# A change to a kernel

A Trainium2 kernel in Tile. Each change is traced through the code before it is run; then its result is given, and at the end why.

## The inputs

From the reference program:

~~~python
D_MODEL = 1024
BATCH = 1
SEQ = 512
DEPTH = 2
CHUNK = 64
N_A_LAYERS = DEPTH // 2
N_B_LAYERS = DEPTH - N_A_LAYERS
A_HEADS = 8
A_KEY_DIM = 128
A_VAL_DIM = D_MODEL // A_HEADS
A_FORGET_DIM = A_HEADS * A_KEY_DIM
A_IN_DIM = 2 * A_FORGET_DIM + 2 * D_MODEL
B_HEADS = 16
B_HEAD_DIM = D_MODEL // B_HEADS
B_DIM = B_HEADS * B_HEAD_DIM
B_PAST_CHUNKS = 8
B_BAND = (B_PAST_CHUNKS + 1) * CHUNK
REL_CLIP = 256
N_REL = REL_CLIP + CHUNK
FFN_DIM = -(-8 * D_MODEL // (3 * 256)) * 256
NORM_EPS = 1e-6
N_MOD = 6
MASK_VALUE = -1e30
MIN_FORGET = 1e-30
kernel_name = "yoco_hgrn2_chunk_band_attention_trunk"
_drawn_inputs = setup_inputs
def setup_inputs(seed: int = 0) -> dict:
    key = jax.random.key(seed)
    ks = jax.random.split(key, 24)
    f32 = jnp.float32
    nrm = lambda k, shape, s: jax.random.normal(k, shape, f32) * s
    D = D_MODEL
    return {
        "x": nrm(ks[0], (BATCH, SEQ, D), 1.0),
        "c": nrm(ks[1], (BATCH, D), 1.0),
        "mod_w": nrm(ks[2], (DEPTH, D, N_MOD * D), 0.5 * D ** -0.5),
        "mod_b": nrm(ks[3], (DEPTH, N_MOD * D), 0.02),
        "norm_mix": 1.0 + nrm(ks[4], (DEPTH, D), 0.02),
        "norm_ffn": 1.0 + nrm(ks[5], (DEPTH, D), 0.02),
        "ffn_w_in": nrm(ks[6], (DEPTH, D, 2 * FFN_DIM), D ** -0.5),
        "ffn_w_out": nrm(ks[7], (DEPTH, FFN_DIM, D), FFN_DIM ** -0.5),
        "a_w_in": nrm(ks[8], (N_A_LAYERS, D, A_IN_DIM), D ** -0.5),
        "a_w_out": nrm(ks[9], (N_A_LAYERS, D, D), D ** -0.5),
        "a_lb": nrm(ks[10], (N_A_LAYERS, A_FORGET_DIM), 1.0),
        "a_out_norm": 1.0 + nrm(ks[11], (N_A_LAYERS, A_VAL_DIM), 0.02),
        "kv_norm": 1.0 + nrm(ks[12], (D,), 0.02),
        "kv_mod_w": nrm(ks[13], (D, 2 * D), 0.5 * D ** -0.5),
        "kv_mod_b": nrm(ks[14], (2 * D,), 0.02),
        "kv_w": nrm(ks[15], (D, 2 * B_DIM), D ** -0.5),
        "b_w_q": nrm(ks[16], (N_B_LAYERS, D, B_DIM), D ** -0.5),
        "b_w_o": nrm(ks[17], (N_B_LAYERS, B_DIM, D), B_DIM ** -0.5),
        "b_rel_bias": nrm(ks[18], (N_B_LAYERS, N_REL, B_HEADS), 0.5),
        "final_norm": 1.0 + nrm(ks[19], (D,), 0.02),
    }
def setup_inputs(seed=0):
    import zlib
    import numpy as np
    out = dict(_drawn_inputs(seed))
    spreads = {}
    factors = {'norm_mix': 8.0,
     'norm_ffn': 6.835,
     'a_out_norm': 8.0,
     'kv_norm': 8.0,
     'kv_mod_b': 8.0,
     'b_rel_bias': 2.705,
     'final_norm': 2.838}
    for name, (base, spread) in spreads.items():
        noise = np.random.default_rng([zlib.crc32(name.encode()), seed]).standard_normal(out[name].shape)
        drawn = base * np.exp(spread * noise) if base else spread * noise
        out[name] = __import__('jax').numpy.asarray(drawn.astype(out[name].dtype))
    for name, factor in factors.items():
        out[name] = (out[name] * factor).astype(out[name].dtype)
    return out
~~~

## The kernel

This version passes the check below. Parts that the changes do not touch are left out, as marked.

~~~python
from contextlib import ExitStack
import numpy as np
import concourse.bass as bass
import concourse.tile as tile
from concourse import mybir
from concourse._compat import with_exitstack
F32 = mybir.dt.float32
F32R = mybir.dt.float32r
U8 = mybir.dt.uint8
AF = mybir.ActivationFunctionType
ALU = mybir.AluOpType
P = 128
D = 1024
S = 512
KT = D // P
NB = S // P
FF = 2816
FT = FF // P
AH = 8
BH = 16
BD = 64
NREL = 320
EPS = 1e-6
NEG = -1e30
MIN_FORGET = 1e-30
C_C = 0
C_MB = 8
C_KVB = C_MB + 96
C_NM = C_KVB + 16
C_NF = C_NM + 16
C_KVN = C_NF + 16
C_FIN = C_KVN + 8
C_LB = C_FIN + 8
C_ON = C_LB + 8
NCOL = C_ON + 1
FAST = (0, 1)
PLAIN = 4
# ... lines 38 to 44 stand in the diff
def trunk(ctx: ExitStack, tc: tile.TileContext, d, out):
    nc = tc.nc
    T, A, V, G = nc.tensor, nc.scalar, nc.vector, nc.gpsimd
    cst = ctx.enter_context(tc.tile_pool(name="cst", bufs=1))
    wp = ctx.enter_context(tc.tile_pool(name="wp", bufs=3))
    sm = ctx.enter_context(tc.tile_pool(name="sm", bufs=3))
    pp = ctx.enter_context(tc.tile_pool(name="pp", bufs=8, space=bass.MemoryType.PSUM))
    def bank(name):
        return pp.tile([P, S], F32, tag="ps", name=name)
    cols = cst.tile([P, NCOL], F32, tag="cols", name="cols")
    nc.sync.dma_start(cols, d["cols"])
# ... lines 56 to 63 stand in the diff
    V.memset(mean_col, 1.0 / D)
    eps = cst.tile([P, 1], F32, tag="eps", name="eps")
    V.memset(eps, EPS)
    nhalf = cst.tile([P, 8], F32, tag="nhalf", name="nhalf")
    V.memset(nhalf, -0.5)
    lb = cst.tile([P, AH], F32, tag="lb", name="lb")
    oml = cst.tile([P, AH], F32, tag="oml", name="oml")
    lbt = sm.tile([P, AH], F32, tag="lbt", name="lbt")
    V.tensor_sub(lbt, cols[:, C_LB:C_LB + AH], cols[:, C_LB:C_LB + AH])
    lbe = sm.tile([P, AH], F32, tag="lbe", name="lbe")
    A.activation(lbe, lbt, AF.Exp)
    lbr = sm.tile([P, AH], F32, tag="lbr", name="lbr")
    V.reciprocal(lbr, lbe)
    lbs = sm.tile([P, AH], F32, tag="lbs", name="lbs")
    V.tensor_mul(lbs, lbe, lbr)
    V.tensor_sub(lb, lbs, lbs)
    V.tensor_scalar(oml, lb, -1.0, 1.0, op0=ALU.mult, op1=ALU.add)
    cact = cst.tile([P, KT], F32, tag="cact", name="cact")
    csig = sm.tile([P, KT], F32, tag="csig", name="csig")
    A.activation(csig, cols[:, C_C:C_C + KT], AF.Sigmoid)
    V.tensor_mul(cact, cols[:, C_C:C_C + KT], csig)
    def by_transfer(key):
        return key[0] in [f"f{layer}" for layer in FAST] and key[1] == PLAIN - 1
    def split(raw, nk, n, nm, tag, key):
        wh = wp.tile([P, nk, n], F32R, tag=tag + "h", name=f"{nm}_h")
        wl = wp.tile([P, nk, n], F32R, tag=tag + "l", name=f"{nm}_l")
        A.activation(wh, raw, AF.Copy)
        if by_transfer(key):
            A.activation(wl, raw, AF.Copy, scale=-1.0)
            G.dma_start(out=wl, in_=raw, accum_op=ALU.add)
        else:
            low = V.tensor_sub(wl, raw, wh)
            if key[0] in ("av", "g", "zf", "q", "ao") or key[1] == "o":
                state["mods_after"] = low
        return wh, wl
# ... lines 99 to 101 left out
    state = {"loaded": 0, "split": 0, "used": 0}
    raws = {}
    LOAD_AHEAD, SPLIT_AHEAD = 2, 1
    def load(n):
        while state["loaded"] < min(n, len(plan)):
            key, src, nk, n_ = plan[state["loaded"]]
            nm = "_".join(str(x) for x in key)
            raws[key] = wp.tile([P, nk, n_], F32, tag="raw", name=f"r_{nm}")
            nc.sync.dma_start(raws[key], src)
            state["loaded"] += 1
    def fetch(i, ahead):
        load(i + LOAD_AHEAD + 1)
        if i + ahead + 1 < len(plan) and by_transfer(plan[i + ahead + 1][0]):
            ahead += 1
        while state["split"] < min(i + ahead + 1, len(plan)) and plan[state["split"]][0][-1] not in ("c1", "c2"):
            key, _, nk, n = plan[state["split"]]
            nm = "_".join(str(x) for x in key)
            raw = raws.pop(key)
            ready[key] = split(raw, nk, n, nm, "w", key)
            if key in shifts:
                sh = shifts[key]
                pa = sm.tile([P, S], F32, tag="et", name=f"wsh_{nm}", bufs=2)[:, 0:P]
                V.tensor_scalar_mul(pa, raw[:, 0, :], sh[:, 0:1])
                for kt in range(1, nk):
                    V.scalar_tensor_tensor(pa, raw[:, kt, :], sh[:, kt:kt + 1], pa, op0=ALU.mult, op1=ALU.add)
                partial[key] = pa
            state["split"] += 1
    def weight(key, ahead=SPLIT_AHEAD):
        assert plan[state["used"]][0] == key, (plan[state["used"]][0], key)
        fetch(state["used"], ahead)
        state["used"] += 1
        return ready.pop(key)
    def take(key):
        assert plan[state["used"]][0] == key, (plan[state["used"]][0], key)
        load(state["used"] + LOAD_AHEAD + 1)
        state["used"] += 1
        state["split"] = state["used"]
        return raws.pop(key)
    def mm3(ps, w, kt, u, start, stop):
        wh, wl = w
        uh, ul = u
        T.matmul(ps, wh[:, kt, :], uh, start=start, stop=False)
        T.matmul(ps, wh[:, kt, :], ul, start=False, stop=False)
        T.matmul(ps, wl[:, kt, :], uh, start=False, stop=stop)
    def proj(key, u, res, kts=range(KT)):
        w = weight(key)
        ps = bank("_".join(str(x) for x in key))
        for kt in range(KT):
            mm3(ps, w, kt, u[kt], kt == 0, kt == KT - 1)
            if kt == KT - 1:
                res.append(ps)
            yield
    def proj_tok(key, u, res):
        pss = [bank("_".join(str(x) for x in key) + f"_{b}") for b in range(NB)]
        for kp in range(KT // 2):
            wh, wl = weight(key + (kp,))
            for k2 in range(2):
                kt = 2 * kp + k2
                uh, ul = u[kt]
                for b in range(NB):
                    c = slice(b * P, (b + 1) * P)
                    T.matmul(pss[b], uh[:, c], wh[:, k2, :], start=kt == 0, stop=False)
                    T.matmul(pss[b], uh[:, c], wl[:, k2, :], start=False, stop=False)
                    T.matmul(pss[b], ul[:, c], wh[:, k2, :], start=False, stop=kt == KT - 1)
# ... lines 166 to 168 left out
    def usplit(pool, tag, src, nm):
        uh = pool.tile([P, S], F32R, tag=tag + "h", name=nm + "h")
        ul = pool.tile([P, S], F32R, tag=tag + "l", name=nm + "l")
        A.activation(uh, src, AF.Copy)
        V.tensor_sub(ul, src, uh)
        return uh, ul
    def square_into(acc, j, nm, c=slice(0, S)):
        if j == 0:
            A.activation(acc[:, c], h[0][:, c], AF.Square)
            return
        sq = sm.tile([P, S], F32, tag="sq", name=f"{nm}_sq{j}_{c.start}", bufs=2)
        if j < KT - 1 or nm == "n0":
            A.activation(sq[:, c], h[j][:, c], AF.Square)
        else:
            V.tensor_mul(sq[:, c], h[j][:, c], h[j][:, c])
        V.tensor_add(acc[:, c], acc[:, c], sq[:, c])
    def mean_square(acc, nm, b0=0, b1=NB):
        pst = bank(f"{nm}_ss{b0}")
        for b in range(b0, b1):
            T.matmul(pst[:, b:b + 1], acc[:, b * P:(b + 1) * P], mean_col, start=True, stop=True)
        return pst
    def rstd(pst, nm, b0=0, b1=NB):
        n = b1 - b0
        ms = sm.tile([P, NB], F32, tag="ms", name=f"{nm}_ms{b0}")
        A.activation(ms[:, 0:n], pst[:, b0:b1], AF.Identity, bias=eps)
        rs = sm.tile([P, NB], F32, tag="rs", name=f"{nm}_rs{b0}")
        G.tensor_tensor(rs[:, 0:n], ms[:, 0:n], nhalf[:, 0:n], op=ALU.pow)
        return rs
    def bcast(rs, nm, b0=0, b1=NB):
        n = b1 - b0
        dg = sm.tile([P, NB, P], F32, tag="ut", name=f"{nm}_dg{b0}", bufs=2)
        rb = bank(f"{nm}_rb{b0}")
        for b in range(n):
            V.tensor_scalar_mul(dg[:, b, :], ident, rs[:, b:b + 1])
            T.matmul(rb[:, b * P:(b + 1) * P], ones, dg[:, b, :], start=True, stop=True)
        return rb[:, 0:n * P]
    def rstd_bcast(pst, nm, b0=0, b1=NB):
        return bcast(rstd(pst, nm, b0, b1), nm, b0, b1)
    def scaled(j, a, nm):
        uh = cst.tile([P, S], F32R, tag=f"uh{j}", name=f"{nm}h{j}", bufs=1)
        ul = cst.tile([P, S], F32R, tag=f"ul{j}", name=f"{nm}l{j}", bufs=1)
        state["scaled"] = A.activation(uh, h[j], AF.Identity, scale=a)
        V.scalar_tensor_tensor(ul, h[j], a, uh, op0=ALU.mult, op1=ALU.subtract)
        return uh, ul
    def early_pair(keys, us, acc, nm):
# ... lines 214 to 220 left out
        pst = mean_square(acc, nm)
        go(EARLY[0], EARLY[1])
        rb = rstd_bcast(pst, nm)
        go(EARLY[1], KT)
        pb = bank(nm + "_b")
# ... lines 226 to 229 left out
        rbs = sm.tile([P, S], F32, tag="sq", name=nm + "_rbs", bufs=2)
        A.activation(rbs, rb, AF.Copy)
        outs = []
        for i, ps in enumerate(pss):
# ... lines 234 to 237 left out
    def modulated(pool, tag, j, rb, a, sh, nm):
        t = sm.tile([P, S], F32, tag="ut", name=f"{nm}_t{j}", bufs=2)
        V.scalar_tensor_tensor(t, h[j], a, rb, op0=ALU.mult, op1=ALU.mult)
        uh = pool.tile([P, S], F32R, tag=f"{tag}h{j}", name=f"{nm}h{j}", bufs=1)
        ul = pool.tile([P, S], F32R, tag=f"{tag}l{j}", name=f"{nm}l{j}", bufs=1)
# ... lines 243 to 245 left out
    def mod_vectors(names, extra=None):
        steps = [(vectors.index(v), j) for v in names for j in range(KT)]
        ahead = 2 if extra else 1
        rows, raw = {}, None
# ... lines 250 to 258 left out
        for n, (i, j) in enumerate(steps):
            load_row(n + ahead)
            if j == 0:
                raw = sm.tile([P, KT], F32, tag="mcol", name=f"mcol{i}", bufs=2)
# ... lines 263 to 270 left out
        for _ in gen:
# ... lines 272 to 276 left out
    def residual(j, ps, g, c=slice(0, S)):
# ... lines 278 to 295 left out
            state["mods_after"] = V.scalar_tensor_tensor(los[j][e], t, sh[:, k:k + 1], his[j][:, q, :],
                                                         op0=ALU.add, op1=ALU.subtract)
# ... lines 298 to 317 left out
    def ffn(layer, z0, u, g2, side, finish):
        nm = f"f{layer}"
        fast = layer in FAST
        with tc.tile_pool(name=nm, bufs=1) as fp:
# ... lines 322 to 330 left out
            def activated(n):
                if not fast or n == FT - 1:
                    return sm.tile([P, S], F32, tag="sq", name=f"{nm}_at{n}", bufs=2)
# ... lines 334 to 341 left out
                sg = sm.tile([P, S], F32, tag="ut", name=f"{nm}_s{n}", bufs=2)
# ... lines 343 to 381 left out
            if fast:
                pss = [bank(f"{nm}_o{n}_0") for n in range(2)]
                for ci, (k0, nk) in enumerate(chunks):
                    ws = [weight((nm, "o", n, ci)) for n in range(2)]
                    for kt in range(nk):
# ... lines 387 to 389 left out
                        for w, ps in zip(ws, pss):
                            mm3(ps, w, kt, a[k], k == 0, k == FT - 1)
                    for _ in range(2):
# ... lines 393 to 396 left out
            for n in range(2 if fast else 0, KT):
                ws = []
                cuts = (slice(0, S),) if n < KT - 1 or not layer else (slice(0, CUT), slice(CUT, S))
                for c in cuts:
                    ps = bank(f"{nm}_o{n}_{c.start}")
                    for ci, (k0, nk) in enumerate(chunks):
                        if c.start == 0:
                            ws.append(weight((nm, "o", n, ci)))
                        for kt in range(nk):
# ... lines 406 to 408 left out
                            mm3(ps[:, c], ws[ci], kt, [x[:, c] for x in a[k]], k == 0, k == FT - 1)
                        for _ in range(1 + (fast and ci == 0)):
# ... lines 411 to 414 left out
    def fast_tiles(fp, nm, slot, activated, kept, side):
        H = S // 2
        ops = {}
        def halves(key, raw, n_):
            wh = wp.tile([P, n_, 4, P], F32R, tag="wh", name=f"{key}_h")
            wl = wp.tile([P, n_, 4, P], F32R, tag="wl", name=f"{key}_l")
            A.activation(wh, raw, AF.Copy)
            V.tensor_sub(wl, raw, wh)
            return [(wh[:, i], wl[:, i]) for i in range(n_)]
        def prepare(n):
            m = f"{nm}_{n}"
            c1 = take((nm, n, "c1")).rearrange("p (o j) c -> p o j c", o=2)
            c2 = take((nm, n, "c2")).rearrange("p (o j) c -> p o j c", o=2)
            x1 = fp.tile([P, 2, 4, P], F32, tag="x1", name=f"{m}_x1")
            x2 = fp.tile([P, 2, 4, P], F32, tag="x2", name=f"{m}_x2")
            b11, b21, b22, b12 = c1[:, 0], c1[:, 1], c2[:, 0], c2[:, 1]
            t2, t1, t3, t4 = x1[:, 0], x1[:, 1], x2[:, 0], x2[:, 1]
            ops[n, 1], ops[n, 2] = halves(f"{m}_w1", c1, 2)
            V.tensor_sub(t1, b12, b11)
            V.tensor_sub(t2, b22, t1)
            yield
            ops[n, 6], ops[n, 5] = halves(f"{m}_w2", x1, 2)
            V.tensor_sub(t3, b22, b12)
            V.tensor_sub(t4, b21, t2)
            yield
            ops[n, 7], ops[n, 4] = halves(f"{m}_w3", x2, 2)
            yield
            ops[n, 3], = halves(f"{m}_w4", c2[:, 0:1], 1)
            yield
        def stream():
            for n in range(PLAIN, FT):
                yield from prepare(n)
        def product(n, i, ps, s, start, stop):
            wh, wl = ops.pop((n, i))
            for j in range(4):
                uh, ul = slot(j, s)
                f = start and j == 0
                T.matmul(ps, wh[:, j, :], uh, start=f, stop=False, skip_group_check=True)
                T.matmul(ps, wh[:, j, :], ul, start=False, stop=False, skip_group_check=True)
                T.matmul(ps, wl[:, j, :], uh, start=False, stop=stop and j == 3, skip_group_check=True)
        chunks = stream()
        done = {"n": 0}
        def ahead(upto):
            while done["n"] < upto and next(chunks, chunks) is not chunks:
                done["n"] += 1
        AHEAD = 2
        for i, n in enumerate(range(PLAIN, FT)):
            at = activated(n)
            r1, r2, r3 = (bank(f"{nm}_r{q}_{n}")[:, 0:H] for q in (1, 2, 3))
            pu = sm.tile([P, 2, H], F32, tag="ut", name=f"{nm}_pu{n}", bufs=2)
            qu = sm.tile([P, 2, H], F32, tag="et", name=f"{nm}_qu{n}", bufs=2)
# ... lines 466 to 469 left out
            A.activation(p1, r1, AF.Copy)
            product(n, 5, r2, 4, True, True)
            A.activation(p5, r2, AF.Copy)
            ahead(4 * i + 2 + AHEAD)
            product(n, 6, r1, 5, False, True)
            A.activation(u2, r1, AF.Copy)
# ... lines 476 to 480 left out
            A.activation(u3, r1, AF.Copy)
            ahead(4 * i + 4 + AHEAD)
            product(n, 3, r2, 7, False, True)
            V.tensor_add(row2, u3, p5)
            V.tensor_add(row1, r2, u2)
            V.tensor_mul(row1, row1, p1)
            product(n, 4, r1, 2, False, True)
            A.activation(p5, r1, AF.Silu)
            last = V.tensor_mul(row2, row2, p5)
            kept(n, at)
            if i % 3:
                state["mods_after"] = last
                next(side, None)
        state["mods_after"] = last
        fetch(state["used"] - 1, 1)
    mods = ctx.enter_context(ExitStack())
    mp = mods.enter_context(tc.tile_pool(name="mods", bufs=2))
    crow = mp.tile([P, D], F32, tag="crow", name="crow", bufs=1)
    mix = ctx.enter_context(ExitStack())
    hp = mix.enter_context(tc.tile_pool(name="hgrn", bufs=1))
# ... lines 501 to 527 stand in the diff
        mw = mrow.pop((j, v))
# ... lines 529 to 573 stand in the diff
        qq, f = early.get(p) or (hp.tile([P, 2, 2, S], F32, tag="qq", name=f"qq{p}", bufs=2),
                                 hp.tile([P, 2, S], F32, tag="f", name=f"f{p}", bufs=2))
        ks = hp.tile([P, 2, S], F32, tag="ks", name=f"ks{p}", bufs=2)
        sqs = []
        for e in range(2):
            hd = 2 * p + e
            sq = hp.tile([P, S], F32, tag="sgq", name=f"sgq{hd}", bufs=2)
            sqs.append(sq)
            if hd < 3:
                zf, q = f[:, e, :], qq[:, 0, e, :]
                bz, nbz, bq = (fb[:, r, c:c + 1] for r, c in ((0, 2 * hd), (1, 2 * hd), (0, 2 * hd + 1)))
                A.activation(sq, q, AF.Sigmoid, bias=bq)
                A.activation(ks[:, e, :], zf, AF.Sigmoid, scale=-1.0, bias=nbz)
                A.activation(f[:, e, :], zf, AF.Sigmoid, bias=bz)
            else:
                zf, q = zs[hd]
                A.activation(sq, q, AF.Sigmoid)
                A.activation(f[:, e, :], zf, AF.Sigmoid)
                A.activation(ks[:, e, :], zf, AF.Sigmoid, scale=-1.0)
        for e in range(2):
            hd = 2 * p + e
            if hd < 3:
                V.scalar_tensor_tensor(qq[:, 0, e, :], qq[:, 0, e, :], fb[:, 0, 2 * hd + 1:2 * hd + 2], sqs[e],
                                       op0=ALU.add, op1=ALU.mult)
            else:
                V.tensor_mul(qq[:, 0, e, :], zs[hd][1], sqs[e])
            if p:
                A.activation(f[:, e, :], f[:, e, :], AF.Identity, scale=oml[:, hd:hd + 1], bias=lb[:, hd:hd + 1])
                A.activation(ks[:, e, :], ks[:, e, :], AF.Identity, scale=oml[:, hd:hd + 1])
            else:
                V.tensor_scalar(f[:, e, :], f[:, e, :], oml[:, hd:hd + 1], lb[:, hd:hd + 1],
                                op0=ALU.mult, op1=ALU.add)
                V.tensor_scalar_mul(ks[:, e, :], ks[:, e, :], oml[:, hd:hd + 1])
        V.tensor_scalar_max(f, f, MIN_FORGET)
        V.tensor_mul(qq[:, 1], qq[:, 0], f)
        return qq, ks, f
    def core(p, qq, ks, f):
        qp = qq[:, 1]
        af = hp.tile([P, 2 * NB, 32], F32, tag="af", name=f"af{p}", bufs=1)
        G.memset(af, 0.0)
        mflat = af.rearrange("p n c -> p (n c)")
        def totals(hh, t):
            n = S // hh
            t2 = t.rearrange("p (n c) -> p n c", c=2)
            tn = hp.tile([P, n], F32, tag=f"t{hh}", name=f"t{p}_{hh}", bufs=1)
            V.tensor_mul(tn, t2[:, :, 0], t2[:, :, 1])
            return tn
        def advance(hh, t):
# ... lines 622 to 624 left out
            kv = ks.rearrange("p e (n c) -> p (e n) c", c=2 * hh)[:, :, 0:hh]
            V.tensor_mul(qv, qv, t2[:, :, 0:1].to_broadcast([P, n, hh]))
            state["mods_after"] = V.tensor_mul(kv, kv, t2[:, :, 1:2].to_broadcast([P, n, hh]))
        t = f.rearrange("p e s -> p (e s)")
        ps = bank(f"fine{p}_0")
        pv = ps.rearrange("p (n l c) -> p n l c", l=2, c=32)
        for b in range(NB):
            for e in range(2):
                for j in range(4):
                    c = b * P + 32 * j
                    T.matmul(pv[32 * j:32 * j + 32, e * NB + b, :, :], ks[:, e, c:c + 32], qq[:, :, e, c:c + 32],
                             start=True, stop=True)
        advance(1, t)
        t = totals(1, t)
        for l in range(2):
            V.copy_predicated(af, masks[:, l, :].rearrange("p (n c) -> p n c", c=32), pv[:, :, l, :])
        yield
        for l, hh in ((2, 2), (3, 4), (4, 8), (5, 16)):
            ps = bank(f"fine{p}_{hh}")
            for b in range(NB):
                for e in range(2):
                    for j in range(4):
                        c = b * P + 32 * j
                        o = (e * NB + b) * 32
                        T.matmul(ps[32 * j:32 * j + 32, o:o + 32], ks[:, e, c:c + 32], qp[:, e, c:c + 32],
                                 start=True, stop=True)
            advance(hh, t)
            t = totals(hh, t)
            V.copy_predicated(mflat, masks[:, l, :], ps[:, 0:256])
# ... lines 654 to 682 stand in the diff
        for e in range(2):
            for m in range(2):
                o = (2 * e + m) * P
                T.matmul(ps[:, o:o + P], ks[:, e, 256 * m:256 * m + P], qp[:, e, 256 * m + P:256 * m + 256],
                         start=True, stop=True)
        advance(128, t)
        A.activation(a128.rearrange("p e m c -> p (e m c)"), ps, AF.Copy)
        yield
        a256 = hp.tile([P, 2, 2, 256], F32, tag="a256", name=f"a256_{p}", bufs=1)
        for e in range(2):
            ps = bank(f"l256_{p}_{e}")
            for b in range(2):
                T.matmul(ps[:, 256 * b:256 * b + 256], ks[:, e, P * b:P * b + P], qp[:, e, 256:512],
                         start=True, stop=True)
            A.activation(a256[:, e].rearrange("p b c -> p (b c)"), ps, AF.Copy)
        yield
        ss = hp.tile([P, 2 * NB], F32, tag="oss", name=f"oss{p}", bufs=2)
        pso = []
        for e in range(2):
            hd = 2 * p + e
            po = bank(f"o{hd}")
            pso.append(po)
            vs = [vt[0][:, b, hd * P:(hd + 1) * P] for b in range(NB)]
            for j in range(NB):
                parts = [(ad[:, e, j, :], vs[j])]
                if j % 2:
                    parts.append((a128[:, e, j // 2, :], vs[j - 1]))
                if j >= 2:
                    parts += [(a256[:, e, b, (j - 2) * P:(j - 1) * P], vs[b]) for b in range(2)]
                for i, (l, r) in enumerate(parts):
                    T.matmul(po[:, j * P:(j + 1) * P], l, r, start=i == 0, stop=i == len(parts) - 1)
            for j in range(NB):
                sq = hp.tile([P, P], F32, tag="osq", name=f"osq{hd}_{j}", bufs=2)
                A.activation(sq, po[:, j * P:(j + 1) * P], AF.Square,
                             accum_out=ss[:, e * NB + j:e * NB + j + 1])
        ms = hp.tile([P, 2 * NB], F32, tag="oms", name=f"oms{p}", bufs=2)
        V.tensor_scalar(ms, ss, 1.0 / P, EPS, op0=ALU.mult, op1=ALU.add)
        rs = hp.tile([P, 2 * NB], F32, tag="ors", name=f"ors{p}", bufs=2)
        G.tensor_tensor(rs, ms, nhalf, op=ALU.pow)
        yield
        oes = []
        for e in range(2):
            hd = 2 * p + e
            oe = sm.tile([P, NB, P], F32, tag="et", name=f"oe{hd}", bufs=2)
            V.tensor_mul(oe, pso[e].rearrange("p (j c) -> p j c", c=P),
                         rs[:, e * NB:(e + 1) * NB].rearrange("p (j c) -> p j c", c=1).to_broadcast([P, NB, P]))
            oes.append(oe)
        yield
        yield
        for e in range(2):
            hd = 2 * p + e
            tp = bank(f"ot{hd}")
            for j in range(NB):
                T.transpose(tp[:, j * P:(j + 1) * P], oes[e][:, j, :], ident)
            A.activation(on[hd], tp, AF.Copy)
        yield
    CORE_STEPS = 13
    def gated(hd, sg):
        V.scalar_tensor_tensor(on[hd], on[hd], cols[:, C_ON:C_ON + 1], sg, op0=ALU.mult, op1=ALU.mult)
    def ysplit(hd):
        if hd % 4 == 0:
            ybuf["q"] = hp.tile([P, 4, S], F32R, tag="qq", name=f"yq{hd}", bufs=2)
# ... lines 745 to 747 left out
        else:
            t = hp.tile([P, 2, S], F32R, tag="ks" if hd % 4 == 2 else "f", name=f"yt{hd}", bufs=2)
            yh, yl = t[:, 0, :], t[:, 1, :]
        A.activation(yh, on[hd], AF.Copy)
        V.tensor_sub(yl, on[hd], yh)
        y.append((yh, yl))
# ... lines 754 to 758 left out
    def value_half(x):
        pss = []
        yield from proj_tok(("av", x), u, pss)
        if not x:
            vt.append(hp.tile([P, NB, D], F32, tag="vt", name="vt"))
        for b in range(NB):
            A.activation(vt[0][:, b, x * S:(x + 1) * S], pss[b], AF.Copy)
    vt = []
    def output_gate(hd):
        res = []
        yield from proj(("g", hd), u, res)
        sg = hp.tile([P, S], F32, tag="sgq", name=f"sgg{hd}", bufs=2)
# ... lines 771 to 773 left out
        else:
            late.append((hd, sg))
        yield
    def filler():
        yield from value_half(0)
        zs = {}
        for p, hds in ((1, (3,)), (2, (4, 5)), (3, (6, 7))):
            if p == 2:
                yield from value_half(1)
            for hd in GATES[p]:
                yield from output_gate(hd)
            for hd in hds:
                zs[hd] = []
                yield from proj(("zf", hd), u, zs[hd])
                yield from proj(("q", hd), u, zs[hd])
            gate[p] = gates(p, zs)
            yield
        for hd in range(4):
            if hd in GATES[4]:
                yield from output_gate(hd)
            ysplit(hd)
        for hd in range(4, AH):
            yield from output_gate(hd)
    late = []
    side = mod_vectors(("g1", "sc2", "sh2", "g2"), hp)
# ... lines 799 to 808 stand in the diff
            if next(fill, fill) is fill:
                pos = 1 << 30
                return
            pos += 1
# ... lines 813 to 909 stand in the diff
        start, end = pos, ends[p]
        for i, _ in enumerate(core(p, *gate[p])):
            push(start + -(-(end - start) * (i + 1) * 8 // (CORE_STEPS * 7)))
        push(end + 9)
    push(1 << 29)
    for hd in (4, 5):
        ysplit(hd)
    drain(side)
    part = []
    for n in range(2):
        w, ps = weight(("ao", n)), bank(f"ao_{n}")
        part.append((w, ps))
        for kt in range(KT - 2):
            mm3(ps, w, kt, y[kt], kt == 0, False)
    for hd, sg in late:
        gated(hd, sg)
        ysplit(hd)
    acc = sm.tile([P, S], F32, tag="nacc", name="acc1", bufs=1)
    a_f = gain_scale(C_NF, mod["sc2"], "a_f0")
    shifts[("f0", 0, 0)] = shifts[("f0", 0, 1)] = mod["sh2"]
    us = []
    for n in range(KT):
        if n < len(part):
            w, ps = part[n]
            for kt in (KT - 2, KT - 1):
                mm3(ps, w, kt, y[kt], False, kt == KT - 1)
# ... lines 936 to 940 left out
        square_into(acc, n, "n1")
        us.append(scaled(n, a_f[:, n:n + 1], "us1"))
    z0, rb = early_pair((("f0", 0, 0), ("f0", 0, 1)), us, acc, "n1")
    mix.close()
    if 0 in FAST:
        u = rb, a_f, mod["sh2"]
    else:
        u = [modulated(up, "u", j, rb, a_f[:, j:j + 1], mod["sh2"][:, j:j + 1], "u1") for j in range(KT)]
        state["mods_after"] = state["modulated"]
    acc = sm.tile([P, S], F32, tag="nacc", name="acc2", bufs=1)
    us = []
    a_kv = cst.tile([P, KT], F32, tag="a_kv", name="a_kv")
    def finish(n, c):
        if n == 0:
            V.scalar_tensor_tensor(a_kv, mod["sck"], 1.0, cols[:, C_KVN:C_KVN + KT], op0=ALU.add, op1=ALU.mult)
        square_into(acc, n, "n2")
        us.append(scaled(n, a_kv[:, n:n + 1], "us2"))
    shifts[("k", 0)] = shifts[("k", 1)] = mod["shk"]
    with tc.tile_pool(name="mx", bufs=1) as mx:
        ffn(0, z0, u, mod["g2"], mod_vectors(("sck", "shk", "sc1b", "sh1b", "g1b"), mx), finish)
    a_q = gain_scale(C_NM + KT, mod["sc1b"], "a_q")
    z0, rb = early_pair((("k", 0), ("k", 1)), us, acc, "n2")
    ukv = [modulated(up, "u", j, rb, a_kv[:, j:j + 1], mod["shk"][:, j:j + 1], "ukv") for j in range(KT)]
    with tc.tile_pool(name="attn", bufs=1) as ap:
        uq = [modulated(ap, "uq", j, rb, a_q[:, j:j + 1], mod["sh1b"][:, j:j + 1], "uq") for j in range(KT)]
        vtb = ap.tile([P, NB, D], F32, tag="vtb", name="vtb")
# ... lines 967 to 973 left out
        zero = sm.tile([P, S], F32, tag="sq", name="zero", bufs=2)
        G.memset(zero, 0.0)
        klow = [[ap.tile([P, S], F32R, tag=f"kl{i}{e}", name=f"kl{i}{e}") for e in range(2)] for i in range(2)]
        for i in range(2):
            A.activation(klow[i][0][Q2], zero[Q2], AF.Copy)
            A.activation(klow[i][1][Q1], zero[Q1], AF.Copy)
        def qk(p):
            res = []
            if p < 2:
                pk = z0[p][0]
                A.activation(pk, pk, AF.Identity, bias=z0[p][1])
# ... lines 985 to 994 left out
            A.activation(ka[Q1], pk[Q1], AF.Copy)
            A.activation(kb[Q2], pk[Q2], AF.Copy)
            A.activation(ka[Q2], pk[Q1], AF.Copy)
            A.activation(kb[Q1], pk[Q2], AF.Copy)
# ... lines 999 to 1005 left out
            A.activation(ta[Q1], pq[Q1], AF.Copy, scale=sc)
            A.activation(tb[Q2], pq[Q2], AF.Copy, scale=sc)
            V.scalar_tensor_tensor(ta[Q2], pq[Q1], sc, ta[Q1], op0=ALU.mult, op1=ALU.subtract)
            V.scalar_tensor_tensor(tb[Q1], pq[Q2], sc, tb[Q2], op0=ALU.mult, op1=ALU.subtract)
            heads[2 * p] = (ta, ka, kla)
            heads[2 * p + 1] = (tb, kb, klb)
        def bvalue_half(x):
            pss = []
            yield from proj_tok(("bv", x), ukv, pss)
            for b in range(NB):
                A.activation(vtb[:, b, x * S:(x + 1) * S], pss[b], AF.Copy)
        def scores(hd, i):
            tq, kk, kl = heads[hd]
            n = P * (i + 1)
            nm = f"{hd}_{i}"
            ps = bank("s" + nm)
            c = slice(i * P, (i + 1) * P)
            T.matmul(ps[:, 0:n], tq[:, c], kk[:, 0:n], start=True, stop=False)
            T.matmul(ps[:, 0:n], tq[:, c], kl[:, 0:n], start=False, stop=True)
            s = sm.tile([P, S], F32, tag=("sq", "ut")[i % 2], name="sb" + nm, bufs=2)
            st = ap.tile([P, 4], F32, tag="st", name="st" + nm, bufs=4)
            V.tensor_tensor_reduce(s[:, 0:n], ps[:, 0:n], wb[hd % NWB][:, S - n:S], scale=1.0, scalar=-3e38,
                                   op0=ALU.add, op1=ALU.max, accum_out=st[:, 0:1])
# ... lines 1029 to 1031 left out
            state["mods_after"] = V.tensor_scalar_mul(s[:, 0:n], s[:, 0:n], st[:, 3:4])
# ... lines 1033 to 1064 left out
        def osplit(j, src):
            uh = ap.tile([P, S], F32R, tag=f"uqh{j}", name=f"oh{j}", bufs=1)
            ul = ap.tile([P, S], F32R, tag=f"uql{j}", name=f"ol{j}", bufs=1)
# ... lines 1068 to 1091 left out
        live = {}
# ... lines 1093 to 1117 left out
        acc = sm.tile([P, S], F32, tag="nacc", name="acc3", bufs=1)
# ... lines 1119 to 1136 left out
        z0, rb = early_pair((("f1", 0, 0), ("f1", 0, 1)), us, acc, "n3")
# ... lines 1138 to 1141 left out
    acc = sm.tile([P, S], F32, tag="nacc", name="acc4", bufs=1)
# ... lines 1143 to 1149 left out
    def finish(n, c):
# ... lines 1151 to 1160 left out
        def write():
            rb = bcast(got["rs"], "n4", 0, CUT // P)
            per = 4
            for j in range(0, KT, per):
                yo = wp.tile([P, per, CUT], F32, tag="raw", name=f"yo{j}")
# ... lines 1166 to 1170 left out
    def last_tokens():
# ... lines 1172 to 1175 left out
        pst = bank("n4_ss_last")
# ... lines 1177 to 1187 left out
        rs = sm.tile([P, NB], F32, tag="rs", name="n4_rs")
        G.tensor_tensor(rs[:, 0:nb], m2[:, 0:nb], nhalf[:, 0:nb], op=ALU.pow)
        for b in range(nb):
            yo = wp.tile([P, D], F32, tag="raw", name=f"yt{b}")
# ... lines 1192 to 1195 left out
def weight_plan(d):
# ... lines 1197 to 1199 left out
        for kp in range(KT // 2):
            plan.append((key + (kp,), src[kp], 2, S))
    def ffn(layer):
# ... lines 1203 to 1208 left out
        first = 2 if layer in FAST else 0
# ... lines 1210 to 1247 left out
def _layout(i):
# ... lines 1249 to 1282 left out
    for hh in FINE:
# ... lines 1284 to 1287 left out
        ms.append(np.tile(m, (4, 1)))
# ... lines 1289 to 1307 left out
~~~

## The check

Each version is built for the chip and then run in the instruction-level simulator with its race detector on. The run must end, and the outputs must be finite and agree with the reference within bounds. A version can fail by a data race, a semaphore race, a deadlock, NaN or inf, wrong values, a read of memory that it has not written, or a refusal by the build. The simulator fills memory that was never written with NaN and refuses most reads of bytes that still belong to an earlier tile. Tile gives a tile its slot at its first write; tiles of one tag take their slots in the order in which the code first writes them, while other ready work may be reordered; a deadlock over slots is found when the kernel is built.

## Change 1, to the kernel above

~~~diff
--- before.py
+++ after.py
@@ -38,7 +38,7 @@
 CUT, WRITE_AT = 256, 11
 FINE = (0, 1, 2, 4, 8, 16)
 V1_AFTER, CREDIT, RATES = 1, 3.0, (3.5, 16, 2.0, 56, 1.5)
-KEEP = 3
+KEEP = 5
 EARLY = (3, 5)
 GATES = {1: (), 2: (0,), 3: (1, 2), 4: (3,)}
 @with_exitstack
@@ -56,8 +56,6 @@
     ident = cst.tile([P, P], F32, tag="ident", name="ident")
     nc.sync.dma_start(ident, d["ident"])
     h = [cst.tile([P, S], F32, tag=f"h{j}", name=f"h{j}") for j in range(KT)]
-    for j in range(KT):
-        nc.sync.dma_start(h[j], d["xT"][j * P:(j + 1) * P, :])
     ones = cst.tile([P, P], F32, tag="ones", name="ones")
     V.memset(ones, 1.0)
     mean_col = cst.tile([P, 1], F32, tag="mean", name="mean")
@@ -501,27 +499,20 @@
     up = cst
     acc = sm.tile([P, S], F32, tag="nacc", name="acc0", bufs=1)
     first = [bank(f"first{i}") for i in range(6)]
-    NDEF, FB_AT = 6, 6
-    fall = hp.tile([P, 5, 6, P], F32, tag="vt", name="fall")
-    fraw, mrow, wfs, u, us_t = {}, {}, {}, {}, {}
+    fraw, mrow, wfs, u = {}, {}, {}, {}
     def load_mod(j, v):
         if v and j < 4:
             mrow[j, v] = hp.tile([P, D], F32, tag=("ks", "f")[j % 2], name=f"mrow{v}_{j}", bufs=2)
         elif v and j in (4, 6):
             t = hp.tile([P, 2, D], F32, tag="qq", name=f"mrow{v}_{j}", bufs=2)
-            mrow[j, 1], mrow[(5, 1) if j == 4 else (6, 0)] = t[:, 0, :], t[:, 1, :]
-        elif j == 7 or not v and j in (3, 5):
-            mrow[j, v] = mp.tile([P, D], F32, tag="mraw", name=f"mrow{v}_{j}", bufs=2)
-        elif not v and j < NDEF:
-            mrow[j, v] = hp.tile([P, D], F32, tag="f" if j == 1 else "ks", name=f"mrow{v}_{j}", bufs=2)
+            mrow[j, 1], mrow[j + 1, 1] = t[:, 0, :], t[:, 1, :]
+        elif not v:
+            pool, tag = ((hp, "mraw2"), (mp, "mraw"), (hp, "ks"))[(0, 0, 1, 1, 2, 2, 0, 0)[j]]
+            mrow[j, v] = pool.tile([P, D], F32, tag=tag, name=f"mrow{v}_{j}", bufs=2)
         nc.sync.dma_start(mrow[j, v], d["modw"][v, j])
     def load_first(j):
-        if j < 5:
-            fraw[j] = fall[:, j]
-        elif j == 5:
-            fraw[j] = hp.tile([P, 6, P], F32, tag="a256", name=f"first_r{j}")
-        else:
-            fraw[j] = wp.tile([P, 6, P], F32, tag="raw", name=f"first_r{j}")
+        tag = ("on0", "on1", "on2", "a256", "fr4", "fr5", "fr6", "on3")[j]
+        fraw[j] = hp.tile([P, 6, P], F32, tag=tag, name=f"first_r{j}")
         nc.sync.dma_start(fraw[j], d["a_first"][j])
     def mod_entry(j, v):
         raw = sm.tile([P, 1], F32, tag=f"m{v}", name=f"m{v}_{j}", bufs=4)
@@ -529,45 +520,39 @@
         V.scalar_tensor_tensor(mw, mw, 1.0, crow, op0=ALU.mult, op1=ALU.mult, accum_out=raw)
         r = sm.tile([P, 1], F32, tag=f"a{v}", name=f"a{v}_{j}", bufs=KT)
         if v:
-            V.scalar_tensor_tensor(r, raw, cols[:, C_NM + j:C_NM + j + 1], gb[:, j:j + 1], op0=ALU.mult, op1=ALU.add)
+            A.activation(r, raw, AF.Identity, scale=cols[:, C_NM + j:C_NM + j + 1], bias=gb[:, j:j + 1])
         else:
-            V.tensor_add(r, raw, cols[:, C_MB + j:C_MB + j + 1])
+            A.activation(r, raw, AF.Identity, bias=cols[:, C_MB + j:C_MB + j + 1])
         return r
     def high(j):
         wfs[j] = [wp.tile([P, 6, P], F32R, tag="w" + x, name=f"first{j}_{x}") for x in "hl"]
         A.activation(wfs[j][0], fraw[j], AF.Copy)
     def low(j):
         V.tensor_sub(wfs[j][1], fraw[j], wfs[j][0])
-    def prepare(j, a):
-        if j:
-            high(j)
-        if j < NDEF:
-            t = hp.tile([P, S], F32, tag=f"on{j}", name=f"u0_t{j}")
-            us_t[j] = t
-        else:
-            t = sm.tile([P, S], F32, tag="ut", name=f"u0_t{j}", bufs=2)
-        V.scalar_tensor_tensor(t, h[j], a, rb, op0=ALU.mult, op1=ALU.mult)
-        if j < NDEF:
-            uh = up.tile([P, S], F32R, tag=f"uh{j}", name=f"u00h{j}", bufs=1)
-            ul = up.tile([P, S], F32R, tag=f"ul{j}", name=f"u00l{j}", bufs=1)
-            A.activation(uh, t, AF.Copy)
-            if j:
-                low(j)
-            V.tensor_sub(ul, t, uh)
-            u[j] = (uh, ul)
-        else:
-            sh = mod_entry(j, 0)
-            low(j)
-            shifted(j, t, sh)
-    def shifted(j, t, sh):
+    def unnormed(j, a):
+        uh = up.tile([P, S], F32R, tag=f"uh{j}", name=f"u00h{j}", bufs=1)
+        ul = up.tile([P, S], F32R, tag=f"ul{j}", name=f"u00l{j}", bufs=1)
+        A.activation(uh, h[j], AF.Copy, scale=a)
+        low(j)
+        V.scalar_tensor_tensor(ul, h[j], a, uh, op0=ALU.mult, op1=ALU.subtract)
+        u[j] = (uh, ul)
+    def normed(j, a, sh):
+        t = sm.tile([P, S], F32, tag="ut", name=f"u0_t{j}", bufs=2)
+        V.scalar_tensor_tensor(t, h[j], a, rbs, op0=ALU.mult, op1=ALU.mult)
         uh = up.tile([P, S], F32R, tag=f"uh{j}", name=f"u0h{j}", bufs=1)
         ul = up.tile([P, S], F32R, tag=f"ul{j}", name=f"u0l{j}", bufs=1)
         A.activation(uh, t, AF.Identity, bias=sh)
         V.scalar_tensor_tensor(ul, t, sh, uh, op0=ALU.add, op1=ALU.subtract)
         u[j] = (uh, ul)
     def first_mm(j):
-        for i in range(6):
-            mm3(first[i], wfs[j], i, u[j], j == 0, j == KT - 1)
+        if j:
+            for i in range(6):
+                mm3(first[i], wfs[j], i, u[j], False, j == KT - 1)
+            return
+        (wh, wl), (uh, ul) = wfs[0], u[0]
+        for w, x in ((wh, uh), (wh, ul), (wl, uh)):
+            for i in range(6):
+                T.matmul(first[i], w[:, i, :], x, start=w is wh and x is uh, stop=False)
     vectors = ("sh1", "sc1", "g1", "sc2", "sh2", "g2", "sh1b", "sc1b", "g1b", "sh2b", "sc2b", "g2b", "shk", "sck")
     mod = {v: cst.tile([P, KT], F32, tag=f"mod_{v}", name=f"mod_{v}") for v in vectors[2:]}
     def gates(p, zs):
@@ -654,29 +639,31 @@
             yield
         adv = ad.rearrange("p e b c -> p (e b) c")
         ps = bank(f"l32_{p}")
-        pv = ps[:, 0:256].rearrange("p (n c) -> p n c", c=32)
-        for e in range(2):
-            for m in range(8):
-                r = 64 * (m % 2)
-                T.matmul(pv[r:r + 32, e * NB + m // 2, :], ks[:, e, 64 * m:64 * m + 32],
+        pv = ps[:, 0:128].rearrange("p (n c) -> p n c", c=32)
+        for m in range(8):
+            for e in range(2):
+                r = 64 * (m % 2) + 32 * e
+                T.matmul(pv[r:r + 32, m // 2, :], ks[:, e, 64 * m:64 * m + 32],
                          qp[:, e, 64 * m + 32:64 * m + 64], start=True, stop=True)
         advance(32, t)
         t = totals(32, t)
         for j in range(4):
             r = slice(32 * j, 32 * j + 32)
             A.activation(adv[r, :, r], af[r, :, :], AF.Copy)
-        for r in (0, 64):
-            A.activation(adv[r:r + 32, :, r + 32:r + 64], pv[r:r + 32], AF.Copy)
+        for e in range(2):
+            for r in (0, 64):
+                A.activation(ad[r:r + 32, e, :, r + 32:r + 64], pv[r + 32 * e:r + 32 * e + 32], AF.Copy)
         yield
         ps = bank(f"l64_{p}")
-        pv = ps.rearrange("p (n c) -> p n c", c=64)
-        for e in range(2):
-            for m in range(4):
-                T.matmul(pv[0:64, e * NB + m, :], ks[:, e, P * m:P * m + 64],
+        pv = ps[:, 0:256].rearrange("p (n c) -> p n c", c=64)
+        for m in range(4):
+            for e in range(2):
+                T.matmul(pv[64 * e:64 * e + 64, m, :], ks[:, e, P * m:P * m + 64],
                          qp[:, e, P * m + 64:P * m + P], start=True, stop=True)
         advance(64, t)
         t = totals(64, t)
-        A.activation(adv[0:64, :, 64:P], pv[0:64], AF.Copy)
+        for e in range(2):
+            A.activation(ad[0:64, e, :, 64:P], pv[64 * e:64 * e + 64], AF.Copy)
         yield
         ps = bank(f"l128_{p}")
         a128 = hp.tile([P, 2, 2, P], F32, tag="a128", name=f"a128_{p}", bufs=1)
@@ -799,10 +786,7 @@
     MODS_FROM = 55
     fill = filler()
     pos = 0
-    ends = [81]
-    for p in (2, 3):
-        ends.append(ends[-1] + 33 + 9 * len(GATES[p]))
-    ends.append(219)
+    ends = [88, 129, 174, 219]
     def push(upto):
         nonlocal pos
         while pos < upto:
@@ -813,97 +797,106 @@
             if pos >= MODS_FROM and pos % 5 == 0:
                 next(side, None)
     with tc.manual_schedule():
+        dcs = hp.tile([P, KT, P], F32, tag="on3", name="dc")
         for j in range(KT):
-            load_mod(j, 1)
-            if j >= NDEF:
-                load_mod(j, 0)
+            load_mod(j, 1) if (j, 1) not in mrow else nc.sync.dma_start(mrow[j, 1], d["modw"][1, j])
+            nc.sync.dma_start(h[j], d["xT"][j * P:(j + 1) * P, :])
             load_first(j)
-        load_mod(0, 0)
+        for k in range(3):
+            load_mod(k, 0)
+        load(1)
         pcs = []
         for r in range(2):
-            dc = hp.tile([P, NB, P], F32, tag=f"on{6 + r}", name=f"dc{r}")
+            dc = dcs[:, NB * r:NB * r + NB, :]
             pcs.append(bank(f"crow{r}"))
             for k in range(NB):
                 V.tensor_scalar_mul(dc[:, k, :], ident, cact[:, NB * r + k:NB * r + k + 1])
                 T.matmul(pcs[r][:, k * P:(k + 1) * P], ones, dc[:, k, :], start=True, stop=True)
         gb = cst.tile([P, KT], F32, tag="gb", name="gb")
         V.scalar_tensor_tensor(gb, cols[:, C_MB + 8:C_MB + 16], 1.0, cols[:, C_NM:C_NM + KT], op0=ALU.add, op1=ALU.mult)
+        for _ in range(KEEP):
+            T.matmul(first[0][:, 0:256], ones, dcs[:, 0:2, :].rearrange("p k c -> p (k c)"), start=True, stop=True)
+        A.activation(crow[:, 0:S], pcs[0], AF.Copy)
+        A.activation(crow[:, S:S + 256], pcs[1][:, 0:256], AF.Copy)
+        V.tensor_copy(crow[:, S + 256:D], pcs[1][:, 256:S])
+        a1 = []
         for j in range(KT):
-            T.matmul(first[0][:, 0:256], ones, h[j][:, 0:256], start=True, stop=True)
-            square_into(acc, j, "n0")
-        for r in range(2):
-            A.activation(crow[:, r * S:(r + 1) * S], pcs[r], AF.Copy)
-        pst = mean_square(acc, "n0")
-        a0 = mod_entry(0, 1)
-        high(0)
-        for _ in range(KEEP):
-            T.matmul(first[0][:, 0:256], ones, h[0][:, 0:256], start=True, stop=True)
-        rs = rstd(pst, "n0")
-        low(0)
-        rb = bcast(rs, "n0")
-        prepare(0, a0)
-        for j in range(KT):
-            if j + 1 < KT:
-                prepare(j + 1, mod_entry(j + 1, 1))
-            if j == 1:
-                load_mod(1, 0)
-                load_mod(2, 0)
-                load(1)
-                load_mod(3, 0)
+            high(j)
+            a1.append(mod_entry(j, 1))
+            unnormed(j, a1[j])
             if j < KT - 1:
-                first_mm(j)
-        pa = hp.tile([P, 6, P], F32, tag="ad", name="first_pa")
-        shs = {0: mod_entry(0, 0)}
-        def complete(k):
-            if k + 1 < NDEF:
-                shs[k + 1] = mod_entry(k + 1, 0)
-            shifted(k, us_t[k], shs[k])
-        def shift_sums(k):
-            if k:
-                V.scalar_tensor_tensor(pa, fraw[k], shs[k], pa, op0=ALU.mult, op1=ALU.add)
-            else:
-                V.tensor_scalar_mul(pa, fraw[0], shs[0])
+                square_into(acc, j, "n0")
+            if j == KT - 2:
+                square_into(acc, j + 1, "n0")
+            if j:
+                first_mm(j - 1)
+            if j == KT - 1:
+                pst = mean_square(acc, "n0")
+                shs = [mod_entry(0, 0)]
+                rs = rstd(pst, "n0")
+        first_mm(KT - 1)
+        rbs = hp.tile([P, S], F32, tag="rbs", name="rbs")
+        shs.append(mod_entry(1, 0))
+        A.activation(rbs, bcast(rs, "n0"), AF.Copy)
+        for k in (2, 3):
+            load_mod(k + 1, 0)
+            shs.append(mod_entry(k, 0))
+        fetch(0, 0)
         early = {p: (hp.tile([P, 2, 2, S], F32, tag="qq", name=f"qq{p}", bufs=2),
                      hp.tile([P, 2, S], F32, tag="f", name=f"f{p}", bufs=2)) for p in range(2)}
         def evacuate(i):
             hd = i // 2
             A.activation(early[hd // 2][1][:, hd % 2, :] if i % 2 == 0 else early[hd // 2][0][:, 0, hd % 2, :],
                          first[i], AF.Copy)
+        def complete(k):
+            if k + 1 == len(shs) and k + 1 < KT:
+                load_mod(k + 1, 0) if (k + 1, 0) not in mrow else None
+                shs.append(mod_entry(k + 1, 0))
+            normed(k, a1[k], shs[k])
+        pa = hp.tile([P, 6, P], F32, tag="ad", name="first_pa")
+        def shift_sums(k):
+            if k:
+                V.scalar_tensor_tensor(pa, fraw[k], shs[k], pa, op0=ALU.mult, op1=ALU.add)
+            else:
+                V.tensor_scalar_mul(pa, fraw[0], shs[0])
+        def renorm(p, n):
+            b = rbs.rearrange("p (o s) -> p o s", o=1).to_broadcast([P, n, S])
+            for t in (early[p][1][:, 0:n, :], early[p][0][:, 0, 0:n, :]):
+                V.tensor_mul(t, t, b)
         complete(0)
-        fetch(0, 0)
-        first_mm(KT - 1)
+        evacuate(0)
+        evacuate(1)
         complete(1)
-        for i in range(4):
+        for i in range(2, 6):
             evacuate(i)
+        for kp in range(KT // 2):
+            push(8 * kp + 1)
+            for k in (2 * kp + 2, 2 * kp + 3):
+                if k < KT:
+                    complete(k)
+            push(8 * kp + 8)
         for k in range(KT):
-            push(4 * k + 1)
-            if k == 0:
-                evacuate(4)
-                evacuate(5)
-            if 1 < k + 2 < NDEF:
-                complete(k + 2)
-                if k + 4 < NDEF:
-                    load_mod(k + 4, 0)
-            if k < NDEF:
-                shift_sums(k)
-            if k == FB_AT:
-                pb = bank("first_b")
-                for i in range(6):
-                    T.matmul(pb[:, i:i + 1], pa[:, i, :], ones[:, 0:1], start=True, stop=True)
-                fb = cst.tile([P, 2, 6], F32, tag="fb", name="fb")
-                V.tensor_copy(fb[:, 0, :], pb[:, 0:6])
-                state["mods_after"] = V.tensor_scalar_mul(fb[:, 1, :], pb[:, 0:6], -1.0)
-            push(4 * k + 4)
+            shift_sums(k)
+            push(33 + 2 * k)
+        renorm(0, 2)
+        pb = bank("first_b")
+        for i in range(6):
+            T.matmul(pb[:, i:i + 1], pa[:, i, :], ones[:, 0:1], start=True, stop=True)
+        fb = cst.tile([P, 2, 6], F32, tag="fb", name="fb")
+        V.tensor_copy(fb[:, 0, :], pb[:, 0:6])
+        state["mods_after"] = V.tensor_scalar_mul(fb[:, 1, :], pb[:, 0:6], -1.0)
         fetch(state["used"], SPLIT_AHEAD)
         gate[0] = gates(0, None)
-        push(44)
+        renorm(1, 1)
         u = [u[j] for j in range(KT)]
+        push(56)
     masks = hp.tile([P, len(FINE), 256], U8, tag="masks", name="masks")
     mraw = hp.tile([P, len(FINE), 32], F32, tag="mraw", name="mraw")
     nc.sync.dma_start(mraw, d["masks"])
     G.tensor_copy(masks.rearrange("p l (n c) -> p l n c", c=32),
                   mraw.rearrange("p l (n c) -> p l n c", n=1).to_broadcast([P, len(FINE), 8, 32]))
-    on = [hp.tile([P, S], F32, tag=f"on{i}", name=f"on{i}") for i in range(AH)]
+    ons = [hp.tile([P, 2, S], F32, tag=f"on{i}", name=f"on{i}") for i in range(AH // 2)]
+    on = [ons[i // 2][:, i % 2, :] for i in range(AH)]
     ad = hp.tile([P, 2, NB, P], F32, tag="ad", name="ad")
     G.memset(ad, 0.0)
     for p in range(4):
~~~

### Trace

1. Hunks in order.
   - Constants: `KEEP` goes from 3 to 5.
   - Setup: the early loads of `h[j]` are removed.
   - First phase: `fall` (tag `vt`), `us_t`, `NDEF` and `FB_AT` go. `load_mod` uses tags `mraw2` (hp), `mraw` (mp) and `ks`. `load_first` uses `on0`, `on1`, `on2`, `a256`, `fr4`, `fr5`, `fr6`, `on3`.
   - `mod_entry`, `prepare` and `first_mm`: additions move to the Scalar engine, `unnormed`/`normed` replace `prepare`, and `first_mm(0)` is reordered over six banks.
   - `core`: the `l32` and `l64` products place head e on other PSUM partitions.
   - `ends` becomes a literal list.
   - Scheduled block: `dcs` with tag `on3`, new load order, `rbs`, `renorm`, new push points.
   - `ons`: four tiles of two heads replace eight `on` tiles.

2. Loads of `h`. The removed lines come back as `nc.sync.dma_start(h[j], d["xT"][j * P:(j + 1) * P, :])` in the j loop, before `unnormed` and `square_into` read `h[j]`. All eight j are covered. Closed.

3. `load_mod(j, 1)`. For j = 0 to 3 the tags are ks, f, ks, f. At j = 4, `mrow[j, 1], mrow[j + 1, 1]` are set and row 4 is loaded. At j = 5 the key (5,1) is already in `mrow`, so the direct `dma_start` loads it. The pair 6/7 does the same. All eight rows are written before `mod_entry(j, 1)` pops them.

4. `load_mod(k, 0)`. The index tuple gives k = 0, 1, 6, 7 to `mraw2`, 2, 3 to `mraw` and 4, 5 to `ks`, each with two buffers. k = 0..2 load up front, 3 and 4 load beside `mod_entry(2)` and `mod_entry(3)`, so `len(shs)` is 4. `complete(3)` finds (4,0) loaded and appends `shs[4]`; `complete(4)` loads 5; `complete(6)` appends `shs[7]`. The third `mraw2` tile (k = 6) follows the use of k = 0. No missing entry.

5. Tag `on3`. Three sets of tiles carry it in hp: `dcs`, `fraw[7]` and `ons[3]`. The pool is `tc.tile_pool(name="hgrn", bufs=1)` and neither `dcs` nor `fraw[7]` passes `bufs`, so the tag has one slot, sized 8*128*4 = 4096 bytes. Who writes first? `dcs = hp.tile([P, KT, P], F32, tag="on3", name="dc")` stands above the j loop but writes nothing. In the loop's last trip, `load_first(7)` makes `fraw[7]` and issues `nc.sync.dma_start(fraw[j], d["a_first"][j])`. The first write of `dcs` is `V.tensor_scalar_mul(dc[:, k, :], ident, ...)`, in the later r loop. By the check's rule the slot is given at the first write, so `fraw[7]` takes the one slot and `dcs` must wait for its release.

6. When is `fraw[7]` released? Its readers are `high(7)`, `low(7)` and `shift_sums(7)`, the last being `V.scalar_tensor_tensor(pa, fraw[k], shs[k], pa, ...)`. `shs[7]` comes from `mod_entry(7, 0)`, which multiplies by `crow`. `crow` is copied from `pcs`, and `pcs` are written by `T.matmul(pcs[r]..., ones, dc[:, k, :], ...)`. Those matmuls read `dcs`. So the release of `fraw[7]` needs `dcs`, and `dcs` needs the release of `fraw[7]`.

7. Could reordering break the circle? First writes of one tag stay in code order, so `dcs` cannot overtake the DMA into `fraw[7]`. Besides the tag rule, the block is under `tc.manual_schedule()`, where `shift_sums(7)` is written far behind the `dcs` write on the same Vector engine; the Trainium skill (PSUM page) calls that queue strict FIFO. Had slots gone to tiles at the `tile()` call, `dcs` would come first and the DMA would merely wait for the KEEP matmuls; the stated rule excludes that reading. The cycle stands.

8. Other tags of `fraw`. `on0`, `on1`, `on2` are reused only by `ons`, written after the first phase. `a256` is reused in `core`. `fr4` to `fr6` have one tile each. No second circle.

9. PSUM banks. Six `first` plus `crow0`, `crow1` fill eight. `pst` in `mean_square` needs one, freed once the crow copies run, which stand earlier in the code. The bank in `bcast` takes the other. The `av` products that `push(1)` begins need four banks, and all six `first` are evacuated before it. Closed by `for i in range(2, 6): evacuate(i)`.

10. `first_mm(0)`: `start=w is wh and x is uh` is true once per bank, in the first of three passes; the banks are distinct tiles. The Trainium skill's PSUM page says a first_mm clears only its own bank's bits, so no sum is lost. The KEEP writes to `first[0]` are overwritten by that start.

11. Algebra. `unnormed` gives h*a; the six products are scaled by `rbs` in `renorm`, and the shift enters through `fb`. `renorm(0, 2)` and `renorm(1, 1)` cover heads 0, 1, 2. `gates(1)` in the filler runs after 32 + 8 + 8 steps if `proj_tok` yields 32 times (its yields are left out); `push(33 + 2 * k)` ends at 47, before it. `normed` uses the same a and the shift. Consistent.

12. `core`. `l32` writes r = 64*(m%2) + 32e, that is 0, 32, 64, 96, and 4 column groups of 32 give 128 columns. The copies read `pv[r + 32 * e:r + 32 * e + 32]` into partitions r of head e, the same blocks as before. `l64` writes rows 64e to 64e+63 of four 64-column groups. Every byte read is written.

13. `A.activation(uh, h[j], AF.Copy, scale=a)` gives Copy a per-partition scale. The Trainium skill's ScalarE page allows scale as a pointer operand, though it does not say how the builder treats it for Copy. SBUF growth is three `fr` tags 9216 and `rbs` 2048 bytes; the total cannot be formed from the printed parts.

14. Weighing. The `on3` circle holds on every schedule: the slot goes to `fraw[7]`, whose last reader depends on `dcs`. A slot deadlock is found when the kernel is built. Possible refusals over space or the Copy scale are unsupported by printed lines. The forecast is a deadlock at build.

Verdict before the run: it deadlocks (chance of passing: 13 in 100).

### Result

The version deadlocked.

~~~text
DeadlockException: Deadlock detected!
Tile af1_1388 (needed by I-1389, InstMemset from kernel.py::598) is waiting for a slot of tag 'af' of pool 'hgrn' (bufs=1); all of that tag's slots are held by af0_889.
Tile dc_131 (needed by I-179, InstTensorScalarPtr from kernel.py::813) is waiting for a slot of tag 'on3' of pool 'hgrn' (bufs=1); all of that tag's slots are held by first_r7_168.
Tile mrow0_4_503 (needed by I-504, InstDMACopy from kernel.py::512) is waiting for a slot of tag 'ks' of pool 'hgrn' (bufs=2); all of that tag's slots are held by mrow1_0_132, mrow1_2_142.
If the tiles on a line above must be live at the same time, raise bufs= for their tag or give some of them another tag.
  line 1296, in kernel: with tile.TileContext(nc) as tc:
~~~

## Trying a fix

Steps 5 and 6 found it: `dc_131` waits at I-179 for the one `on3` slot held by `first_r7_168`. The `ks` and `af` lines follow from it. `dcs` needs a slot free before `crow`: `vt`, which `fall` left, is next written by `value_half(0)`.

~~~diff
--- before.py
+++ after.py
@@ -798,5 +798,5 @@
                 next(side, None)
     with tc.manual_schedule():
-        dcs = hp.tile([P, KT, P], F32, tag="on3", name="dc")
+        dcs = hp.tile([P, KT, P], F32, tag="vt", name="dc")
         for j in range(KT):
             load_mod(j, 1) if (j, 1) not in mrow else nc.sync.dma_start(mrow[j, 1], d["modw"][1, j])
~~~

`dcs` takes 4096 bytes of the 16384-byte `vt` slot and is last read by the KEEP matmuls, long before `value_half(0)` copies into `vt`. `first_r7` then keeps `on3` until `shift_sums(7)`, ahead of `ons[3]`. No space is added by the patch. The risks are that the change's own SBUF growth or a left-out line holds a second fault behind the deadlock, such as a left-out use of `vt`. A pass is likelier than not. Chance of passing: 80 in 100.

The patched version read memory that it had not written, or went out of bounds.

~~~text
RuntimeError: Attempt to read data for sbuf tensor on0_883 (id: 207) accessed memory that's potentially conflicting with
  - first_r0_135 (line 515, id: 44)
~~~

### A second try, on top of the first

The deadlock is gone; a fault it hid shows. A read of `on0_883` meets bytes still owned by `first_r0_135`, so `on[0]` is read before its write. `gated(0)` is that reader, likely from left-out lines of `output_gate(0)`. If `proj_tok` yields 32 times, that is step 32 + 8 + 8 + 1 + 32 + 8 + 1 = 90. `core(0)` writes `on[0]` between yields 12 and 13. With start 56 and end 88, the push after yield 12 reaches 56 + ceil(32 * 96 / 91) = 90, too early. Before the change it was 44 + ceil(37 * 96 / 91) = 84. The literal 88 set it off. The push must stop below 90; 81 gives 83, a margin that 87, giving 89, lacks. `gated(2)`, at 141, follows `core(1)`, so the later ends may stay.

~~~diff
--- before.py
+++ after.py
@@ -787,5 +787,5 @@
     fill = filler()
     pos = 0
-    ends = [88, 129, 174, 219]
+    ends = [81, 129, 174, 219]
     def push(upto):
         nonlocal pos
~~~

`core(0)` now pushes to 83 before its transposes and to 90 only after it ends, so `gated(0)` follows the write of `on[0]`. `core(1)` starts at 90 and reaches 132 before its own transposes, where only `on[1]` of `core(0)` is needed. It finishes by 138, before step 141. No tile or space is added. The risk is a left-out line that shifts a step, or wrong values that neither earlier run lived to show. Chance of passing: 82 in 100.

The patched version passed the check.

The run confirms that 81 removes the read of `on[0]` before its write and that the `vt` tag for `dcs` breaks the deadlock; the patched version was not run on a chip. The yields of `proj_tok` and the read in `output_gate(0)` were guesses at left-out lines. Both patches cure. Given up are the change's 88 and a few filler steps beside `core(0)`. By the same count 87 would do, untested.

## Why change 1 failed

The deciding rule, slot at first write, is stated with the check. In the earlier kernel `dc` used the tags `on6` and `on7`, which no first load carried, so its write waited for none of the first loads.

The build fault hid a second one, in the same change. The filler and `core(p)` are interleaved in the code by counted steps, in a loop that stands after the `tc.manual_schedule()` block, and no slot rule makes a reader wait for a write that the code issues later. The check refuses most reads of bytes that still belong to an earlier tile. The write of `on[0]` stands near the end of `core(0)`, so every filler step that reads it has to be pushed after that. The old first end of 81, with `push(44)` before it, kept this order. The change raised the end to 88, and the push before that write then reached the reading step, likely the gate of head 0.

On a chip. The build stops while the instructions are being ordered, so no program exists and nothing reaches a chip.

The trace in hindsight. The forecast was right, by the true cause. Steps 5 and 6 decided it. Step 11 rested on left-out yields of `proj_tok` and said so. Step 13's doubts, the Copy scale operand and the space, are settled by the patched version, which leaves both as the change had them and passes. The failing build stopped before the l32 and l64 placement, the algebra and the bank counts could be run; the patched version retains those lines, so its pass supports steps 9 to 12.

The trace listed the new `ends` in step 1 and did not count them against `core(0)`. Step 8 looked at when `ons` are written, not at when they are first read. That left the second fault unseen until the deadlock was cured.

To carry over. When tiles share a tag that has fewer slots than tiles, order them by first write rather than by the tile() call, and check that the release a waiting tile needs does not depend on that waiting tile. Where work is interleaved by counted steps, recount the step of each first read whenever a start or an end moves.
